# A change to a kernel

A Trainium2 kernel in Tile. Each change is traced through the code before it is run; then its result is given, and at the end why.

## The inputs

From the reference program:

~~~python
D_MODEL = 1024
BATCH = 1
SEQ = 1024
DEPTH = 1
PLE_DIM = 256
POOL_GROUPS = 4
POOL_WIDTH = D_MODEL // 2
POOL_GROUP_DIM = POOL_WIDTH // POOL_GROUPS
POOL_WINDOWS = (2, 4, 8, 16)
MAX_WINDOW = 16
LRU_WIDTH = D_MODEL
LRU_HEADS = 8
LRU_HEAD_DIM = LRU_WIDTH // LRU_HEADS
CONV_WIDTH = 4
LRU_C = 8.0
N_BRANCHES = 2
D_FF = ((8 * D_MODEL // 3 + 255) // 256) * 256
RMS_EPS = 1e-6
IN_COLS = POOL_WIDTH + 2 * LRU_WIDTH + N_BRANCHES * D_MODEL
kernel_name = "hybrid_pool_rglru_gated_block"
_drawn_inputs = setup_inputs
def setup_inputs(seed: int = 0) -> dict:
    key = jax.random.key(seed)
    ks = jax.random.split(key, 32)
    f32 = jnp.float32
    nrm = lambda k, shape, fan_in: jax.random.normal(k, shape, f32) * (fan_in ** -0.5)
    gain = lambda k, shape: 1.0 + 0.02 * jax.random.normal(k, shape, f32)
    small = lambda k, shape: 0.02 * jax.random.normal(k, shape, f32)
    u = jax.random.uniform(ks[14], (DEPTH, LRU_WIDTH), f32, 0.9, 0.999)
    s = u ** (1.0 / LRU_C)
    lru_lambda = jnp.log(s) - jnp.log1p(-s)
    return {
        "x": jax.random.normal(ks[0], (BATCH, SEQ, D_MODEL), f32),
        "p": jax.random.normal(ks[1], (DEPTH, BATCH, SEQ, PLE_DIM), f32),
        "norm1_g": gain(ks[2], (DEPTH, D_MODEL)),
        "w_in": nrm(ks[3], (DEPTH, D_MODEL, IN_COLS), D_MODEL),
        "b_gate": small(ks[4], (DEPTH, N_BRANCHES, D_MODEL)),
        "pool_w": nrm(ks[5], (DEPTH, POOL_GROUPS, POOL_GROUP_DIM, POOL_GROUP_DIM), POOL_GROUP_DIM),
        "pool_scale": 1.0 + 0.1 * jax.random.normal(ks[6], (DEPTH, POOL_WIDTH), f32),
        "pool_proj": nrm(ks[7], (DEPTH, POOL_WIDTH, D_MODEL), POOL_WIDTH),
        "conv_w": nrm(ks[8], (DEPTH, CONV_WIDTH, LRU_WIDTH), CONV_WIDTH),
        "conv_b": small(ks[9], (DEPTH, LRU_WIDTH)),
        "w_rg": nrm(ks[10], (DEPTH, LRU_HEADS, LRU_HEAD_DIM, LRU_HEAD_DIM), LRU_HEAD_DIM),
        "b_rg": small(ks[11], (DEPTH, LRU_HEADS, LRU_HEAD_DIM)),
        "w_ig": nrm(ks[12], (DEPTH, LRU_HEADS, LRU_HEAD_DIM, LRU_HEAD_DIM), LRU_HEAD_DIM),
        "b_ig": small(ks[13], (DEPTH, LRU_HEADS, LRU_HEAD_DIM)),
        "lru_lambda": lru_lambda,
        "lru_proj": nrm(ks[15], (DEPTH, LRU_WIDTH, D_MODEL), LRU_WIDTH),
        "w_out": nrm(ks[16], (DEPTH, D_MODEL, D_MODEL), D_MODEL),
        "norm2_g": gain(ks[17], (DEPTH, D_MODEL)),
        "w_ffn_in": nrm(ks[18], (DEPTH, D_MODEL, 2 * D_FF), D_MODEL),
        "w_ffn_out": nrm(ks[19], (DEPTH, D_FF, D_MODEL), D_FF),
        "ple_norm_g": gain(ks[20], (DEPTH, D_MODEL)),
        "w_ple_gate": nrm(ks[21], (DEPTH, D_MODEL, D_MODEL), D_MODEL),
        "w_ple_proj": nrm(ks[22], (DEPTH, PLE_DIM, D_MODEL), PLE_DIM),
        "final_g": gain(ks[23], (D_MODEL,)),
    }
def setup_inputs(seed=0):
    import zlib
    import numpy as np
    out = dict(_drawn_inputs(seed))
    spreads = {}
    factors = {'norm1_g': 5.045,
     'b_gate': 8.0,
     'b_rg': 8.0,
     'b_ig': 8.0,
     'norm2_g': 4.582,
     'ple_norm_g': 8.0,
     'final_g': 2.904}
    for name, (base, spread) in spreads.items():
        noise = np.random.default_rng([zlib.crc32(name.encode()), seed]).standard_normal(out[name].shape)
        drawn = base * np.exp(spread * noise) if base else spread * noise
        out[name] = __import__('jax').numpy.asarray(drawn.astype(out[name].dtype))
    for name, factor in factors.items():
        out[name] = (out[name] * factor).astype(out[name].dtype)
    return out
~~~

## The kernel

This version passes the check below.

~~~python
from collections import deque
from contextlib import ExitStack
import concourse.bass as bass
import concourse.tile as tile
from concourse import mybir
from concourse._compat import with_exitstack
F32 = mybir.dt.float32
BF16 = mybir.dt.bfloat16
F32R = mybir.dt.float32r
AF = mybir.ActivationFunctionType
ALU = mybir.AluOpType
ET = mybir.EngineType
P = 128
D = 1024
T = 1024
H = 512
KD = D // P
DFF = 2816
NJ = DFF // P
PLE = 256
KP = PLE // P
NG = 4
NH = 8
EPS = 1e-6
LRU_C = 8.0
NA = 51
NWARM = 10
NFIRST = 4
NHOLD = 4
CHUNKS = ((0, 3), (3, 7), (7, 11))
AHEAD = 3
LOADS = 2
RATE = 0.5
C_G1, C_BG, C_PS, C_CW, C_CB, C_BR, C_BI, C_LAM, C_G2, C_G3, C_GF = (
    0, 8, 24, 28, 60, 68, 76, 84, 92, 100, 108)
NCONST = 116
PRODUCT = {1: ("A11", "B11", "A"), 2: ("A12", "B21", "B"), 3: ("S4", "B22", "C"),
           4: ("A22", "T4", "A"), 5: ("S1", "T1", "C"), 6: ("S2", "T2", "A"), 7: ("S3", "T3", "A")}
class Unit:
    def __init__(self, wops, emit, post=None, pre=None, us=2.7):
        self.wops, self.emit, self.post, self.pre, self.us = wops, emit, post, pre, us
        self.ahead, self.loads = AHEAD, LOADS
        self.early = None
@with_exitstack
def hybrid_block(ctx: ExitStack, tc: tile.TileContext, xT, pT, vec, w_in, w_rgig, w_pool,
                 w_pproj, w_lru, w_out, w_fin, w_fout, w_pg, w_pp, outT):
    nc = tc.nc
    act, dve, pool, pe = nc.scalar, nc.vector, nc.gpsimd, nc.tensor
    cp = ctx.enter_context(tc.tile_pool(name="cp", bufs=1))
    ap_ = ctx.enter_context(tc.tile_pool(name="ap", bufs=1))
    dp = ctx.enter_context(tc.tile_pool(name="dp", bufs=1, space=bass.MemoryType.DRAM))
    pp = ctx.enter_context(tc.tile_pool(name="pp", bufs=8, space=bass.MemoryType.PSUM))
    ctx.enter_context(tc.manual_schedule(engines={ET.PE, ET.SP, ET.DVE, ET.Activation, ET.Pool}))
    def at(name, dt=F32):
        return ap_.tile([P, T], dt, name=name, tag="a", bufs=NA)
    def ps():
        return pp.tile([P, H], F32, name="ps", tag="ps")
    def spill(name):
        return dp.tile([P, T], F32, name=name, tag=name)
    LOW, HIGH = slice(0, H), slice(H, T)
    def store(out, x):
        pool.dma_start(out, x)
    warm = cp.tile([P, H], BF16, name="warm")
    dve.memset(warm, 1.0)
    wps = ps()
    for _ in range(NWARM):
        pe.matmul(wps, warm[:, :P], warm, start=True, stop=True)
    cv = cp.tile([P, NCONST], F32, name="cv")
    mean = cp.tile([P, 1], F32, name="mean")
    pool.memset(mean, 1.0 / D)
    ident = cp.tile([P, P], F32, name="ident")
    pool.memset(ident, 1.0)
    pool.affine_select(ident, ident, pattern=[[-1, P]], compare_op=ALU.is_equal, fill=0.0, base=0,
                       channel_multiplier=1)
    icnt = cp.tile([P, 16], F32, name="icnt")
    for t in range(16):
        pool.memset(icnt[:, t:t + 1], 1.0 / (t + 1))
    def col(base, i):
        return cv[:, base + i:base + i + 1]
    def hi(op, x):
        act.copy(op[:, :x.shape[1]], x)
    def lo(op, x):
        n = x.shape[1]
        dve.tensor_tensor(op[:, H:H + n], x, op[:, :n].bitcast(F32), ALU.subtract)
    def split(x, name):
        ops = at(name, F32R), at(name, F32R)
        for op, s in zip(ops, (LOW, HIGH)):
            hi(op, x[:, s])
        for op, s in zip(ops, (LOW, HIGH)):
            lo(op, x[:, s])
        return ops
    def split_scaled(x, scale, name):
        ops = at(name, F32R), at(name, F32R)
        for op, s in zip(ops, (LOW, HIGH)):
            act.activation(op[:, :H], x[:, s], AF.Copy, scale=scale)
        for op, s in zip(ops, (LOW, HIGH)):
            dve.scalar_tensor_tensor(op[:, H:], x[:, s], scale, op[:, :H].bitcast(F32), ALU.mult,
                                     ALU.subtract)
        return ops
    class Raw:
        def __init__(self, src):
            self.src, self.tile = src, None
        def load(self):
            if self.tile is None:
                n = self.src.shape[-1]
                self.tile = at("wr")
                nc.sync.dma_start(self.tile[:, :n], self.src)
    class Direct:
        def __init__(self, raw, a, b):
            self.raw, self.a, self.b = raw, a, b
        def load(self):
            self.raw.load()
        def first(self):
            self.x = self.raw.tile[:, self.a:self.b]
            self.op = at("w", F32R)
            hi(self.op, self.x)
        def second(self):
            lo(self.op, self.x)
            del self.x
    class PairOf:
        def __init__(self, src1, src2, shared, j):
            self.r1, self.r2 = Raw(src1), Raw(src2)
            self.shared, self.j = shared, j
            self.n = src1.shape[-1] // 2
        def place(self, name):
            n = self.n
            if name == "S2":
                t = self.shared[self.j // 2]
                return t[:, :n] if self.j % 2 == 0 else t[:, H:H + n]
            r, right = {"A11": (self.r1, 0), "S3": (self.r1, 0), "A12": (self.r1, 1), "S4": (self.r1, 1),
                        "A21": (self.r2, 0), "S1": (self.r2, 0), "A22": (self.r2, 1)}[name]
            return r.tile[:, right * n:(right + 1) * n]
        def operand(self, name):
            if name == "S2" and self.j // 2 not in self.shared:
                self.shared[self.j // 2] = at("s2")
            for f, out, a, b in {"S1": ((dve.tensor_sub, "S3", "A11", "A21"),
                                        (dve.tensor_add, "S1", "A21", "A22")),
                                 "S2": ((dve.tensor_sub, "S2", "A22", "S3"),),
                                 "S4": ((dve.tensor_sub, "S4", "A12", "S2"),)}.get(name, ()):
                f(self.place(out), self.place(a), self.place(b))
            return at("w", F32R), self.place(name)
    class Sum:
        def __init__(self, pair, name):
            self.pair, self.name = pair, name
        def load(self):
            if self.name in ("A11", "A12"):
                self.pair.r1.load()
            else:
                self.pair.r2.load()
        def first(self):
            self.op, self.x = self.pair.operand(self.name)
            hi(self.op, self.x)
        def second(self):
            lo(self.op, self.x)
            del self.x
    def mm3(bank, wop, c, xop, first, last, more=False):
        a, b = wop[:, c * P:(c + 1) * P], wop[:, H + c * P:H + (c + 1) * P]
        pe.matmul(bank, a, xop[:, :H], start=first, stop=False, skip_group_check=more)
        pe.matmul(bank, a, xop[:, H:], start=False, stop=False, skip_group_check=more)
        pe.matmul(bank, b, xop[:, :H], start=False, stop=last, skip_group_check=more)
    def mm6(banks, wop, c, xops, first, last):
        a, b = wop[:, c * P:(c + 1) * P], wop[:, H + c * P:H + (c + 1) * P]
        for w, s, f, e in ((a, LOW, first, False), (a, HIGH, False, False), (b, LOW, False, last)):
            for bank, xop in zip(banks, xops):
                pe.matmul(bank, w, xop[:, s], start=f, stop=e)
    background = deque()
    have = set()
    credit = [0.0]
    def step(g):
        try:
            return next(g)
        except StopIteration:
            background.remove(g)
            return 0.0
    def run_background(us):
        credit[0] = min(credit[0] + us, 3.0)
        waiting = []
        while credit[0] > 0:
            g = next((g for g in list(background)[:2] if g not in waiting), None)
            if g is None:
                return
            cost = step(g)
            if cost is None:
                waiting.append(g)
            else:
                credit[0] -= cost
                if g in background and len(background) > 1 and background[0] is g:
                    background[0], background[1] = background[1], background[0]
    def force(*keys):
        while any(k not in have for k in keys):
            assert background or inserted, keys
            for g in list(background)[:2]:
                step(g)
            while inserted:
                u = inserted.popleft()
                u.emit()
                u.post()
    def finish(g):
        for _ in g:
            pass
    units = []
    inserted = deque()
    def drive():
        wseq, place = [], {}
        for u in units:
            for w in u.wops:
                if id(w) not in place:
                    place[id(w)] = len(wseq)
                    wseq.append(w)
        loaded = made = done = 0
        at_w = -1
        before = None
        def after():
            if before is not None and before.post is not None:
                before.post()
        for u in units:
            while inserted:
                after()
                before = inserted.popleft()
                before.emit()
            after()
            before = u
            if u.early is not None:
                u.early()
            for w in u.wops:
                at_w = max(at_w, place[id(w)])
            last = min(at_w + u.ahead, len(wseq) - 1)
            while loaded < len(wseq) and loaded <= last + 1 + u.loads:
                wseq[loaded].load()
                loaded += 1
            while done < made and done <= last:
                wseq[done].second()
                done += 1
            while made < len(wseq) and made <= last + 1:
                wseq[made].first()
                made += 1
            while done <= at_w:
                wseq[done].second()
                done += 1
            if u.pre is not None:
                u.pre()
            run_background(u.us * RATE)
            u.emit()
        after()
    def add_square(x, ss, first):
        if first:
            act.activation(ss, x, AF.Square)
        else:
            sq = at("sq")
            act.activation(sq, x, AF.Square)
            dve.tensor_add(ss, ss, sq)
    class Rstd:
        def __init__(self, ss, t0=0, t1=T):
            self.ss, self.t0, self.t1, self.n = ss, t0, t1, (t1 - t0) // P
        def sums(self, last=None):
            n = self.n
            m = ps()
            for i in range(n):
                t = self.t0 + i * P
                pe.matmul(m[:, i:i + 1], self.ss[:, t:t + P], mean, start=True, stop=last is None)
                if last is not None:
                    pe.matmul(m[:, i:i + 1], last[:, i * P:(i + 1) * P], mean, start=False, stop=True)
            sm = cp.tile([P, 3, 8], F32, name="sm", tag="sm", bufs=3)
            v, r, t = (sm[:, i, :n] for i in range(3))
            dve.tensor_scalar(v, m[:, :n], EPS, None, ALU.add)
            act.activation(t, v, AF.Sqrt)
            dve.reciprocal(r, t)
            dve.tensor_mul(t, r, r)
            dve.tensor_mul(t, t, v)
            dve.tensor_scalar(t, t, -0.5, 1.5, ALU.mult, ALU.add)
            dve.tensor_mul(r, r, t)
            self.v, self.r = v, r
        def spread(self, r=None, keep=True):
            r = self.r if r is None else r
            rep = at("rstd") if keep else None
            for b in range(0, self.n, 4):
                bank = ps()
                n = min(4, self.n - b)
                for i in range(n):
                    pe.matmul(bank[:, i * P:(i + 1) * P],
                              r[:, b + i:b + i + 1].broadcast_to([P, P]), ident, start=True, stop=True)
                if not keep:
                    return bank
                act.copy(rep[:, self.t0 + b * P:self.t0 + (b + n) * P], bank[:, :n * P])
            return rep
    class Acts:
        def __init__(self, nk=4):
            self.op, self.a, self.b, self.done, self.nk = {}, {}, {}, set(), nk
            self.steps = [(n, k, s) for n in ORDER for k, s in
                          [(0, 0)] + [p for k in range(1, nk) for p in ((k, 0), (k - 1, 1))] + [(nk - 1, 1)]]
        def source(self, name, k):
            t = (self.b if name in ("B21", "B22") else self.a)[k]
            return t[:, HIGH if name in ("B22", "T3") else LOW]
        def run(self, name, k, second):
            if (name, k, second) in self.done:
                return
            self.done.add((name, k, second))
            x = self.source(name, k)
            if second:
                lo(self.op[name, k], x)
                return
            a = self.a[k]
            if name == "T1":
                dve.tensor_sub(x, a[:, HIGH], x)
            elif name == "T2":
                b = self.b[k]
                dve.tensor_sub(x, b[:, HIGH], x)
                dve.tensor_sub(a[:, HIGH], b[:, HIGH], a[:, HIGH])
            elif name == "T4":
                dve.tensor_sub(x, self.b[k][:, LOW], x)
            self.op[name, k] = at("x" + name, F32R)
            hi(self.op[name, k], x)
        def make(self, name, part=1.0):
            mine = [s for s in self.steps if s[0] == name]
            for s in mine[:-int(-len(mine) * part // 1)]:
                self.run(*s)
    ORDER = ("B11", "T1", "T2", "B21", "T3", "B22", "T4")
    QS = (1, 5, 6, 2, 7, 3, 4)
    def strassen(acts, pairs, out_of, pre=None, nk=4, last=None, groups=None):
        ws = []
        banks = {}
        outs = {}
        n = len(pairs)
        groups = groups or [3] + [2] * ((n - 6) // 2) + [3]
        for size in groups:
            shared = {}
            ws += [PairOf(*p, shared, j) for j, p in enumerate(pairs[len(ws):len(ws) + size])]
        def unit(i, q, where, j, size):
            wname, xname, bname = PRODUCT[q]
            w = Sum(ws[i], wname)
            def emit():
                if (i, bname) not in banks:
                    banks[i, bname] = ps()
                bank = banks[i, bname]
                first = q in (1, 2, 5)
                for k in range(nk):
                    mm3(bank, w.op, k, acts.op[xname, k], first and k == 0, k == nk - 1,
                        not first)
            def post():
                if i not in outs:
                    outs[i] = out_of(i)
                outs[i](q, banks[i, bname])
            u = Unit([w], emit, post, us=0.68 * nk)
            if pre is not None and where == 0:
                u.pre = lambda: pre(q, j, size)
            elif last is not None and where == len(groups) - 1:
                u.pre = lambda: last(q, j, size)
            return u
        i = 0
        for where, size in enumerate(groups):
            units.extend(unit(i + j, q, where, j, size) for q in QS for j in range(size))
            i += size
    def some_operands(acts, k, names):
        for name in names:
            if name == "T2":
                acts.run("T1", k, 0)
                acts.run("T1", k, 1)
            acts.run(name, k, 0)
            yield {"T1": 0.7, "T2": 1.4, "T4": 0.7}.get(name, 0.1)
            yield None
            acts.run(name, k, 1)
            yield 0.7
    def prepare(acts):
        def pre(q, j, size):
            at_q = QS.index(q)
            if j == 0:
                acts.make(ORDER[at_q])
            if at_q + 1 < len(ORDER):
                acts.make(ORDER[at_q + 1], part=(j + 1) / size)
        return pre
    class Plain:
        def __init__(self, then1, then2):
            self.then = then1, then2
            self.z, self.left = None, {2, 3}
        def __call__(self, q, bank):
            if self.z is None:
                self.z = at("z"), at("z")
            self.left.discard(q)
            z1, z2 = self.z
            if q == 1:
                act.copy(z1[:, LOW], bank)
            elif q == 2:
                dve.tensor_add(z1[:, LOW], z1[:, LOW], bank)
            elif q == 6:
                act.copy(z1[:, HIGH], bank)
            elif q == 3:
                dve.tensor_add(z1[:, HIGH], z1[:, HIGH], bank)
            elif q == 5:
                act.copy(z2[:, HIGH], bank)
            elif q == 7:
                dve.tensor_add(z2[:, HIGH], z2[:, HIGH], bank)
            else:
                act.copy(z2[:, LOW], bank)
                self.then[1](z2)
            if q in (2, 3) and not self.left:
                self.then[0](z1)
    ps_raw = [at("pr") for _ in range(KP)]
    xk = [at("x") for _ in range(KD)]
    wpp_ops = [Direct(Raw(w_pp[m]), 0, PLE) for m in range(KD)]
    act.dma_start(cv, vec)
    for k in range(KD):
        nc.sync.dma_start(xk[k], xT[k])
    for k in range(KP):
        nc.sync.dma_start(ps_raw[k], pT[k])
        wpp_ops[k].load()
    for k in range(KP, KD):
        wpp_ops[k].load()
    ss1 = at("ss")
    for k in range(KD):
        add_square(xk[k], ss1, k == 0)
    pops = [(at("p", F32R), at("p", F32R)) for _ in ps_raw]
    for k in range(KP):
        for i in (0, 1):
            for f in (hi, lo):
                f(pops[k][i], ps_raw[k][:, (LOW, HIGH)[i]])
        wpp_ops[k].first()
        wpp_ops[k].second()
    for w in wpp_ops[KP:]:
        w.first()
        w.second()
    e_spill = [spill(f"e{m}") for m in range(KD)]
    norm1 = Rstd(ss1)
    state = {}
    def ple_unit(m):
        banks = []
        w = wpp_ops[m]
        def emit():
            if m == 0:
                norm1.sums()
            banks.extend((ps(), ps()))
            for k in range(KP):
                if k == 1 and m == 2:
                    state["rstd1"] = norm1.spread()
                for bank, xop in zip(banks, pops[k]):
                    mm3(bank, w.op, k, xop, k == 0, k == KP - 1)
        def post():
            e = at("e")
            act.copy(e[:, LOW], banks[0])
            act.copy(e[:, HIGH], banks[1])
            store(e_spill[m], e)
        u = Unit([], emit, post)
        if m < 2:
            u.ahead, u.loads = -2, 6
        else:
            u.ahead = min(2 * m - 4, AHEAD)
        return u
    beside = [ple_unit(m) for m in range(NFIRST, KD)]
    for m in range(NFIRST):
        units.append(ple_unit(m))
    xa = Acts()
    def normed(x, g):
        dve.scalar_tensor_tensor(x, x, g, state["rstd1"], ALU.mult, ALU.mult)
    prepare_x = prepare(xa)
    def pre_z(q, j, size):
        if q == 1 and j:
            for k in (2 * j - 2, 2 * j - 1):
                normed(xk[4 + k], col(C_G1, 4 + k))
                xa.b[k] = xk[4 + k]
        prepare_x(q, j, size)
        if q == 4:
            have.add("xa")
    sc = cp.tile([P, 8, NH], F32, name="sc")
    e_, d_, s_, s2, acc, mx, nsp, psp = (sc[:, i, :] for i in range(8))
    def softplus():
        while "xa" not in have:
            yield None
        lam = cv[:, C_LAM:C_LAM + NH]
        act.activation(e_, lam, AF.Abs)
        act.activation(e_, e_, AF.Exp, scale=-1.0)
        pool.tensor_scalar(d_, e_, 2.0, None, ALU.add)
        yield None
        dve.reciprocal(d_, d_)
        pool.tensor_mul(s_, e_, d_)
        pool.tensor_mul(s2, s_, s_)
        pool.tensor_scalar(acc, s2, 1.0 / 17, 1.0 / 15, ALU.mult, ALU.add)
        for q in (13, 11, 9, 7, 5, 3, 1):
            pool.tensor_mul(acc, acc, s2)
            pool.tensor_scalar(acc, acc, 1.0 / q, None, ALU.add)
        pool.tensor_mul(acc, acc, s_)
        pool.tensor_scalar(mx, lam, -1.0, 0.0, ALU.mult, ALU.max)
        pool.tensor_add(acc, acc, acc)
        pool.tensor_add(acc, acc, mx)
        pool.tensor_scalar(nsp, acc, -LRU_C, None, ALU.mult)
        pool.tensor_scalar(psp, acc, LRU_C, None, ALU.mult)
        yield 0.4
    def kept_operands(a, b, out, k, key):
        acts = Acts(1)
        acts.a[0], acts.b[0] = a, b
        for name in ORDER:
            acts.run(name, 0, 0)
            yield {"T1": 0.7, "T2": 1.4, "T4": 0.7}.get(name, 0.1)
            yield None
            acts.run(name, 0, 1)
            store(out[name, k], acts.op.pop((name, 0)).bitcast(F32))
            yield 0.7
        have.add((key, k))
    class Loaded:
        def __init__(self, src, key, k0, n, order, begin, step):
            self.src, self.key, self.k0, self.op = src, key, k0, {}
            self.order, self.begin, self.step, self.units = order, begin, step, 0
        def load_some(self, every=False):
            n = len(self.order) if every else int((self.units - self.begin) / self.step) + 1
            self.units += 1
            for name, k in self.order[len(self.op):max(n, 0)]:
                force((self.key, self.k0 + k))
                self.op[name, k] = at("l" + name, F32R)
                nc.sync.dma_start(self.op[name, k].bitcast(F32), self.src[name, self.k0 + k])
    gl_spill = [spill(f"gl{c}") for c in range(NH)]
    y_spill = [spill(f"y{c}") for c in range(NH)]
    g_spill = [spill(f"g{i}") for i in range(16)]
    m_spill = [spill(f"mx{i}") for i in range(NG)]
    def chain(c, z):
        while "xa" not in have:
            yield None
        if c % 2:
            for _ in range(5):
                yield None
        xc = at("xc")
        act.activation(xc, z, AF.Identity, scale=col(C_CW, 3 * NH + c), bias=col(C_CB, c))
        yield None
        for j in (2, 1, 0):
            d = 3 - j
            dve.scalar_tensor_tensor(xc[:, d:], z[:, :T - d], col(C_CW, j * NH + c), xc[:, d:],
                                     ALU.mult, ALU.add)
            if j == 2:
                wr = at("wrg")[:, :2 * P]
                nc.sync.dma_start(wr, w_rgig[c])
            yield 1.3
        w = at("wrgo", F32R)
        xo = {0: at("xc0", F32R)}
        hi(w, wr)
        hi(xo[0], xc[:, LOW])
        yield None
        lo(w, wr)
        lo(xo[0], xc[:, LOW])
        yield 1.1
        r, ig = at("r"), at("ig")
        def half(h):
            banks = []
            def emit():
                banks.extend((ps(), ps()))
                for i in (0, 1):
                    mm3(banks[i], w, i, xo[h], True, True)
            def post():
                s = (LOW, HIGH)[h]
                act.activation(r[:, s], banks[0], AF.Sigmoid, bias=col(C_BR, c))
                act.activation(ig[:, s], banks[1], AF.Sigmoid, bias=col(C_BI, c))
                have.add(("rg", c, h))
            return Unit([], emit, post)
        yield None
        inserted.append(half(0))
        xo[1] = at("xc1", F32R)
        hi(xo[1], xc[:, HIGH])
        yield None
        lo(xo[1], xc[:, HIGH])
        yield 0.7
        yield None
        inserted.append(half(1))
        while ("rg", c, 1) not in have:
            yield None
        th, q = at("th"), at("q")
        act.activation(th, r, AF.Tanh, scale=psp[:, c:c + 1])
        act.activation(r, r, AF.Exp, scale=nsp[:, c:c + 1])
        act.activation(q, r, AF.Square)
        dve.tensor_mul(ig, ig, xc)
        yield 1.2
        yield None
        dve.scalar_tensor_tensor(th, q, 1.0, th, ALU.add, ALU.mult)
        dve.tensor_scalar(th, th, 0.0, None, ALU.max)
        yield 1.9
        act.activation(th, th, AF.Sqrt)
        pool.memset(th[:, 0:1], 1.0)
        while ("gl", c) not in have:
            yield None
        gl = at("gl")
        nc.sync.dma_start(gl, gl_spill[c])
        yield None
        dve.tensor_mul(ig, ig, th)
        yield 1.2
        dve.tensor_tensor_scan(ig, r, ig, 0.0, ALU.mult, ALU.add)
        yield 2.3
        dve.tensor_mul(ig, ig, gl)
        yield 1.2
        store(y_spill[c], ig)
        have.add(("y", c))
    wpo = {}
    def pooling(gi, z):
        while "xa" not in have:
            yield None
        w = 2 << gi
        cur = z
        for i in range(gi + 1):
            d = 1 << i
            nxt = at("ws")
            pool.tensor_copy(nxt[:, :d], cur[:, :d])
            dve.tensor_add(nxt[:, d:], cur[:, d:], cur[:, :T - d])
            cur = nxt
            yield 1.3
        wr = at("wrp")[:, :P]
        nc.sync.dma_start(wr, w_pool[:, gi * P:(gi + 1) * P])
        dve.tensor_mul(cur[:, :w], cur[:, :w], icnt[:, :w])
        dve.tensor_sub(cur[:, :w], cur[:, :w], z[:, :w])
        dve.scalar_tensor_tensor(cur[:, w:], cur[:, w:], 1.0 / w, z[:, w:], ALU.mult, ALU.subtract)
        yield 1.6
        wo = at("wpo", F32R)
        xo = {0: at("pl0", F32R)}
        hi(wo, wr)
        hi(xo[0], cur[:, LOW])
        yield None
        lo(wo, wr)
        lo(xo[0], cur[:, LOW])
        yield 0.9
        mx_ = at("mx")
        def half(h):
            bank = []
            def emit():
                bank.append(ps())
                mm3(bank[0], wo, 0, xo[h], True, True)
            def post():
                act.activation(mx_[:, (LOW, HIGH)[h]], bank[0], AF.Copy, scale=col(C_PS, gi))
                if h == 1:
                    store(m_spill[gi], mx_)
                    have.add(("mx", gi))
            return Unit([], emit, post)
        yield None
        inserted.append(half(0))
        xo[1] = at("pl1", F32R)
        hi(xo[1], cur[:, HIGH])
        yield None
        lo(xo[1], cur[:, HIGH])
        yield 0.7
        yield None
        inserted.append(half(1))
        yield 0.1
    ZP, ZL, ZG, ZS = 0, 4, 12, 20
    def then(i):
        def lru(z):
            background.append(chain(i - ZL, z))
            if i == ZL + NH - 1:
                background.append(begin_mixed())
        def pool_(z):
            background.append(pooling(i, z))
        def gelu(z):
            act.activation(z, z, AF.Gelu_apprx_tanh)
            store(gl_spill[i - ZG], z)
            have.add(("gl", i - ZG))
        def gate(z):
            act.activation(z, z, AF.Sigmoid, bias=col(C_BG, i - ZS))
            store(g_spill[i - ZS], z)
        return gate if i >= ZS else gelu if i >= ZG else lru if i >= ZL else pool_
    zs = []
    rest = [(ZS + i, ZS + i + 1) for i in range(0, 16, 2)]
    rest[1:1] = [(ZP, ZP + 1)]
    rest[3:3] = [(ZP + 2, ZP + 3)]
    for c in range(0, NH, 2):
        zs += [(ZL + c, ZL + c + 1), (ZG + c, ZG + c + 1)] + rest[:2]
        rest = rest[2:]
    zs += rest
    background.append(softplus())
    def last_z(q, j, size):
        if q == 6:
            have.add("free")
    strassen(xa, [(w_in[a], w_in[b]) for a, b in zs],
             lambda i: Plain(then(zs[i][0]), then(zs[i][1])), pre_z, last=last_z)
    def early():
        for k in range(4):
            normed(xk[k], col(C_G1, k))
            xa.a[k] = xk[k]
            xa.run("B11", k, 0)
            if k:
                xa.run("B11", k - 1, 1)
        xa.run("B11", 3, 1)
    units[NFIRST].early = early
    for i, u in enumerate(beside):
        units.insert(NFIRST + 1 + 2 * i, u)
    def plain(srcs, nk, xs_of, done, pre=None, side=1, order=None):
        order = order or range(nk)
        mine = {}
        for m, src in enumerate(srcs):
            raws = Raw(src)
            banks = {}
            parts = [(a, min(a + 4, nk)) for a in range(0, nk, 4)]
            for a, b in parts:
                w = Direct(raws, a * P, b * P)
                def emit(m=m, w=w, a=a, b=b, banks=banks):
                    if a == 0:
                        banks[m] = ps(), ps()
                    xs = xs_of()
                    for k in order[a:b]:
                        mm6(banks[m], w.op, k % 4, xs[k], k == order[0], k == order[-1])
                def post(m=m, b=b, banks=banks):
                    if b == nk:
                        done(m, banks[m])
                def before(m=m, a=a):
                    if pre is not None:
                        pre(m, a)
                mine[m, a] = Unit([w], emit, post, before, us=1.36 * (b - a))
        seq = [(m, a) for a, b in parts for m in range(side)]
        seq += [(m, a) for m in range(side, len(srcs)) for a, b in parts]
        units.extend(mine[i] for i in seq)
    mixed, ys = {}, {}
    t0 = {}
    gate_of = {}
    def load_gate(i):
        gate_of[i] = at("g")
        nc.sync.dma_start(gate_of[i], g_spill[i])
    def reload(src, into, key, name):
        x = at(name)
        nc.sync.dma_start(x, src)
        yield None
        yield None
        ops = into[key] = at(name, F32R), at(name, F32R)
        hi(ops[0], x[:, LOW])
        hi(ops[1], x[:, HIGH])
        yield None
        lo(ops[0], x[:, LOW])
        lo(ops[1], x[:, HIGH])
        have.add((name, "op", key))
        yield 1.4
    def begin_mixed():
        while "free" not in have or any(("mx", g) not in have for g in range(NG)):
            yield None
        for gi in range(NG):
            background.append(reload(m_spill[gi], mixed, gi, "mx"))
        load_gate(0)
    def pre_pproj(m, a):
        if m == 0:
            force(*[("y", c) for c in range(NH)], *[("mx", "op", g) for g in range(NG)])
            for c in range(NH):
                background.append(reload(y_spill[c], ys, c, "y"))
        if m + 1 < KD:
            load_gate(m + 1)
    def done_pproj(m, banks):
        g = gate_of.pop(m)
        for b, s in zip(banks, (LOW, HIGH)):
            dve.tensor_mul(g[:, s], g[:, s], b)
        t0[m] = g
    plain([w_pproj[m] for m in range(KD)], NG, lambda: mixed, done_pproj, pre_pproj)
    ms = {}
    def pre_lru(m, a):
        if m == 0 and a == 0:
            force(*[("y", "op", c) for c in range(4)])
            load_gate(8)
        if m == 0 and a == 4:
            force(*[("y", "op", c) for c in range(4, NH)])
        if a == 0 and m + 1 < KD:
            load_gate(8 + m + 1)
    def done_lru(m, banks):
        g = gate_of.pop(8 + m)
        for b, s in zip(banks, (LOW, HIGH)):
            dve.tensor_mul(g[:, s], g[:, s], b)
        dve.tensor_add(g, g, t0.pop(m))
        ms[m] = split(g, "m")
    plain([w_lru[m] for m in range(KD)], KD, lambda: ys, done_lru, pre_lru, 2)
    h_spill = [spill(f"h{m}") for m in range(KD)]
    va = Acts()
    xr = {}
    def load_xr(m):
        xr[m] = at("xr")
        nc.sync.dma_start(xr[m], xT[m])
    def pre_out(m, a):
        if a == 0:
            if m == 0:
                state["ss2"] = at("ss")
                state["rep1"] = norm1.spread()
                load_xr(0)
            if m + 1 < KD:
                load_xr(m + 1)
    def residual(m):
        def then(z):
            h = xr.pop(m)
            for b, s in zip(z, (LOW, HIGH)):
                dve.tensor_add(h[:, s], h[:, s], b)
            store(h_spill[m], h)
            v = at("v")
            dve.scalar_tensor_tensor(v, h, col(C_G2, m), state["rep1"], ALU.mult, ALU.mult)
            if m % 2 == 0:
                va.a[m // 2] = v
                background.append(some_operands(va, m // 2, ("B11", "T1")))
            else:
                va.b[m // 2] = v
                background.append(some_operands(va, m // 2, ("T2",)))
            add_square(h, state["ss2"], m == 0)
            if m == KD - 1:
                state["norm2"] = Rstd(state["ss2"])
        return then
    plain([w_out[m] for m in range(KD)], KD, lambda: ms, lambda m, banks: residual(m)(banks), pre_out, 2)
    f_spill = [spill(f"f{j}") for j in range(NJ)]
    prepare_v = prepare(va)
    def pre_fin(q, j, size):
        prepare_v(q, j, size)
        if q == 5 and j == 0:
            state["norm2"].sums()
            n2 = state["norm2"]
            ratio = cp.tile([P, 8], F32, name="ratio")
            dve.reciprocal(ratio, norm1.r)
            dve.tensor_mul(ratio, ratio, n2.r)
            state["ratio"] = ratio
        if q == 7 and j == 0:
            state["rep2"] = state["norm2"].spread(state["ratio"])
        if q == 4:
            have.add("va")
    class Gated:
        def __init__(self, j):
            self.j, self.g, self.u, self.left = j, None, None, 7
        def __call__(self, q, bank):
            if self.g is None:
                self.g, self.u = at("fg"), at("fu")
            g, u = self.g, self.u
            if q == 1:
                act.copy(g[:, LOW], bank)
            elif q == 2:
                dve.tensor_add(g[:, LOW], g[:, LOW], bank)
            elif q == 6:
                act.copy(g[:, HIGH], bank)
            elif q == 3:
                dve.tensor_add(g[:, HIGH], g[:, HIGH], bank)
            elif q == 5:
                act.copy(u[:, HIGH], bank)
            elif q == 7:
                dve.tensor_add(u[:, HIGH], u[:, HIGH], bank)
            else:
                dve.tensor_mul(u[:, LOW], bank, state["rep2"][:, LOW])
            self.left -= 1
            if not self.left:
                background.append(self.last())
        def last(self):
            while "va" not in have:
                yield None
            rep, g, u = state["rep2"], self.g, self.u
            dve.tensor_mul(g, g, rep)
            act.activation(g, g, AF.Silu)
            dve.tensor_mul(u[:, HIGH], u[:, HIGH], rep[:, HIGH])
            yield 1.9
            yield None
            dve.tensor_mul(u, u, g)
            f_tile[self.j] = u
            yield 1.2
            if self.j % 2:
                k = self.j // 2
                background.append(kept_operands(f_tile.pop(2 * k), f_tile.pop(2 * k + 1), f_spill, k, "f"))
    f_tile = {}
    f_spill = {(n, k): dp.tile([P, T], F32, name=f"f{n}_{k}", tag=f"f{n}_{k}")
               for n in ORDER for k in range(NJ // 2)}
    hs, v2 = {}, {}
    class Residual:
        def __init__(self, c, i):
            self.c, self.i, self.left = c, i, [4, 3]
            if c == 0:
                for m in (2 * i, 2 * i + 1):
                    hs[m] = at("h")
            elif c == 1:
                self.h = at("hr"), at("hr")
                for m, h in zip((2 * i, 2 * i + 1), self.h):
                    nc.sync.dma_start(h, h_spill[m])
        def __call__(self, q, bank):
            h = hs[2 * self.i], hs[2 * self.i + 1]
            for t, s in {1: ((0, LOW),), 2: ((0, LOW),), 6: ((0, HIGH),), 3: ((0, HIGH),),
                         5: ((1, HIGH),), 7: ((1, HIGH),), 4: ((1, LOW),)}[q]:
                if self.c == 0 and q in (1, 5, 6, 4):
                    act.copy(h[t][:, s], bank)
                else:
                    dve.tensor_add(h[t][:, s], h[t][:, s], bank)
                self.left[t] -= 1
                if not self.left[t] and self.c == 1:
                    dve.tensor_add(h[t], h[t], self.h[t])
                if not self.left[t] and self.c == len(CHUNKS) - 1:
                    complete.append(2 * self.i + t)
                    if "room" in have:
                        some_v2()
    complete = deque()
    def some_v2():
        while complete:
            done_fout(complete.popleft())
    def done_fout(m):
        if "ss3" not in state:
            state["ss3"] = at("ss")
            first = True
        else:
            first = False
        v2[m] = split_scaled(hs[m], col(C_G3, m), "v2")
        add_square(hs[m], state["ss3"], first)
    chunks = [Loaded(f_spill, "f", k0, k1 - k0, [(n, k) for n in ORDER for k in range(k1 - k0)],
                     4 if k0 == 0 else 3, 1.1 if k0 == 0 else 0.8) for k0, k1 in CHUNKS]
    def next_chunk(c):
        def last(q, j, size):
            if c < len(CHUNKS):
                chunks[c].load_some()
                return
            if q == QS[3]:
                have.add("room")
            if "room" in have and complete:
                done_fout(complete.popleft())
        return last
    strassen(va, [(w_fin[j], w_fin[NJ + j]) for j in range(NJ)], Gated, pre_fin,
             last=next_chunk(0))
    for c, (k0, k1) in enumerate(CHUNKS):
        def pre_fout(q, j, size, c=c):
            chunks[c].load_some()
        strassen(chunks[c], [(w_fout[2 * i, :, k0 * 2 * P:k1 * 2 * P],
                              w_fout[2 * i + 1, :, k0 * 2 * P:k1 * 2 * P]) for i in range(KD // 2)],
                 lambda i, c=c: Residual(c, i), pre_fout, k1 - k0, next_chunk(c + 1), [2, 2])
    def run_all():
        while background:
            for g in list(background)[:2]:
                step(g)
    es = {}
    def load_e(m):
        es[m] = at("e")
        nc.sync.dma_start(es[m], e_spill[m])
    def ple_gate(m, s, bank, ss, last=False):
        hm = hs[m][:, s]
        g = state["gp"] = at("pg")
        g = g[:, :H]
        dve.tensor_mul(g, bank, state["rstd3"][:, s])
        act.activation(g, g, AF.Sigmoid)
        some()
        dve.tensor_mul(g, g, es[m][:, s])
        dve.tensor_add(hm, hm, g)
        if m == 0:
            act.activation(ss[:, s], hm, AF.Square)
        else:
            sq = at("sq")[:, :H]
            act.activation(sq, hm, AF.Square)
            some()
            if last:
                return sq
            dve.tensor_add(ss[:, s], ss[:, s], sq)
    def put_out(rstd4, m, s):
        hm = hs[m][:, s]
        dve.scalar_tensor_tensor(hm, hm, col(C_GF, m), rstd4, ALU.mult, ALU.mult)
        nc.sync.dma_start(outT[m, :, s], hm)
    todo = deque()
    def some():
        if todo:
            put_out(*todo.popleft())
    def pre_pg(m, a):
        if m == 0 and a == 0:
            run_all()
            state["ss4"] = at("ss4")
            load_e(0)
            load_e(1)
        elif a == 0 and m + 1 < KD:
            load_e(m + 1)
        if m == 0 and a == 4:
            state["norm3"] = Rstd(state["ss3"])
            state["norm3"].sums()
    def done_pg(m, banks):
        if "rstd3" not in state:
            state["rstd3"] = state["norm3"].spread()
        for b, s in zip(banks, (LOW, HIGH)):
            ple_gate(m, s, b, state["ss4"])
    plain([w_pg[m] for m in range(KD - NHOLD)], KD, lambda: v2, done_pg, pre_pg, 3,
          (0, 1, 2, 3, 4, 6, 5, 7))
    tails = {}
    for m in range(KD - NHOLD, KD):
        r = Raw(w_pg[m])
        tails[m] = Direct(r, 0, H), Direct(r, H, T)
    halves = {}
    for p, s in enumerate((LOW, HIGH)):
        for m in range(KD - NHOLD, KD):
            bank = []
            def emit(p=p, m=m, bank=bank):
                bank.append(ps())
                for k in range(KD):
                    if p == 1 and m == KD - NHOLD and k == 5:
                        halves[0] = Rstd(state["ss4"], 0, H)
                        halves[0].sums()
                    mm3(bank[0], tails[m][k // 4].op, k % 4, v2[k][p], k == 0, k == KD - 1)
                if p == 1 and m == KD - NHOLD:
                    rep = halves[0].spread(keep=False)
                    todo.extend((rep, i, LOW) for i in range(KD))
            def post(p=p, m=m, s=s, bank=bank):
                end = p == 1 and m == KD - 1
                sq = ple_gate(m, s, bank[0], state["ss4"], end)
                if not end:
                    some()
                    return
                while todo:
                    some()
                n4 = Rstd(state["ss4"], H, T)
                n4.sums(sq)
                rep = n4.spread(keep=False)
                for i in range(KD):
                    put_out(rep, i, HIGH)
            def pre(p=p, m=m):
                if p == 0 and m + 1 < KD:
                    load_e(m + 1)
            units.append(Unit(list(tails[m]), emit, post, pre, us=5.4))
    drive()
def kernel(**inputs):
    import numpy as np
    import concourse.bacc as bacc
    from concourse.bass_utils import run_bass_kernel_spmd
    a = {k: np.asarray(v) for k, v in inputs.items()}
    def cols(v):
        return v.reshape(-1, P).T
    def tiles(w):
        k, m = w.shape
        return np.ascontiguousarray(
            w.reshape(k // P, P, m // P, P).transpose(2, 1, 0, 3)).reshape(m // P, P, k)
    vec = np.concatenate([
        cols(a["norm1_g"][0]), cols(a["b_gate"][0].reshape(-1)), cols(a["pool_scale"][0]),
        cols(a["conv_w"][0].reshape(-1)), cols(a["conv_b"][0]), cols(a["b_rg"][0].reshape(-1)),
        cols(a["b_ig"][0].reshape(-1)), cols(a["lru_lambda"][0]), cols(a["norm2_g"][0]),
        cols(a["ple_norm_g"][0]), cols(a["final_g"])], axis=1)
    def pairs(w):
        return w.reshape(KD // 2, 2, P, -1).transpose(1, 0, 2, 3).reshape(D, -1)
    blocks = [2 * k + i for k0, k1 in CHUNKS for i in (0, 1) for k in range(k0, k1)]
    arrays = {
        "xT": a["x"][0].T.reshape(KD, P, T),
        "pT": a["p"][0, 0].T.reshape(KP, P, T),
        "vec": vec,
        "w_in": tiles(a["w_in"][0]),
        "w_rgig": np.concatenate([a["w_rg"][0], a["w_ig"][0]], axis=2),
        "w_pool": a["pool_w"][0].transpose(1, 0, 2).reshape(P, NG * P),
        "w_pproj": tiles(a["pool_proj"][0]),
        "w_lru": tiles(a["lru_proj"][0]),
        "w_out": tiles(a["w_out"][0]),
        "w_fin": tiles(pairs(a["w_ffn_in"][0])),
        "w_fout": tiles(a["w_ffn_out"][0].reshape(NJ, P, D)[blocks].reshape(DFF, D)),
        "w_pg": tiles(a["w_ple_gate"][0]),
        "w_pp": tiles(a["w_ple_proj"][0]),
    }
    arrays = {k: np.ascontiguousarray(v) for k, v in arrays.items()}
    nc = bacc.Bacc("TRN2", target_bir_lowering=False, num_devices=1)
    args = [nc.dram_tensor(k, v.shape, F32, kind="ExternalInput").ap() for k, v in arrays.items()]
    args.append(nc.dram_tensor("outT", (KD, P, T), F32, kind="ExternalOutput").ap())
    with tile.TileContext(nc) as tc:
        hybrid_block(tc, *args)
    r = run_bass_kernel_spmd(nc, [arrays], core_ids=[0])
    got = np.asarray(r.results[0]["outT"])
    return np.ascontiguousarray(got.reshape(D, T).T).reshape(1, T, D)
~~~

## The check

Each version is built for the chip and then run in the instruction-level simulator with its race detector on. The run must end, and the outputs must be finite and agree with the reference within bounds. A version can fail by a data race, a semaphore race, a deadlock, NaN or inf, wrong values, a read of memory that it has not written, or a refusal by the build. The simulator fills memory that was never written with NaN and refuses most reads of bytes that still belong to an earlier tile. Tile gives a tile its slot at its first write; tiles of one tag take their slots in the order in which the code first writes them, while other ready work may be reordered; a deadlock over slots is found when the kernel is built.

## Change 1, to the kernel above

~~~diff
--- before.py
+++ after.py
@@ -717,6 +717,15 @@
         lo(ops[1], x[:, HIGH])
         have.add((name, "op", key))
         yield 1.4
+    ya = Acts()
+    def reload_pair(k):
+        t = at("y"), at("y")
+        for i in (0, 1):
+            nc.sync.dma_start(t[i], y_spill[2 * k + i])
+        yield None
+        yield None
+        ya.a[k], ya.b[k] = t
+        yield from some_operands(ya, k, ORDER[:5])
     def begin_mixed():
         while "free" not in have or any(("mx", g) not in have for g in range(NG)):
             yield None
@@ -726,32 +735,44 @@
     def pre_pproj(m, a):
         if m == 0:
             force(*[("y", c) for c in range(NH)], *[("mx", "op", g) for g in range(NG)])
-            for c in range(NH):
-                background.append(reload(y_spill[c], ys, c, "y"))
+            for k in range(NH // 2):
+                background.append(reload_pair(k))
         if m + 1 < KD:
             load_gate(m + 1)
     def done_pproj(m, banks):
         g = gate_of.pop(m)
         for b, s in zip(banks, (LOW, HIGH)):
             dve.tensor_mul(g[:, s], g[:, s], b)
-        t0[m] = g
+        store(t_spill[m], g)
+    t_spill = [spill(f"t{m}") for m in range(KD)]
     plain([w_pproj[m] for m in range(KD)], NG, lambda: mixed, done_pproj, pre_pproj)
     ms = {}
-    def pre_lru(m, a):
-        if m == 0 and a == 0:
-            force(*[("y", "op", c) for c in range(4)])
-            load_gate(8)
-        if m == 0 and a == 4:
-            force(*[("y", "op", c) for c in range(4, NH)])
-        if a == 0 and m + 1 < KD:
-            load_gate(8 + m + 1)
-    def done_lru(m, banks):
-        g = gate_of.pop(8 + m)
-        for b, s in zip(banks, (LOW, HIGH)):
-            dve.tensor_mul(g[:, s], g[:, s], b)
-        dve.tensor_add(g, g, t0.pop(m))
-        ms[m] = split(g, "m")
-    plain([w_lru[m] for m in range(KD)], KD, lambda: ys, done_lru, pre_lru, 2)
+    prepare_y = prepare(ya)
+    def gates_of_group(m0):
+        def pre(q, j, size):
+            i = QS.index(q)
+            if m0 == 0:
+                if i == 0 and j == 0:
+                    while len(ya.b) < NH // 2:
+                        for g in list(background)[:2]:
+                            step(g)
+                prepare_y(q, j, size)
+            if j == 0 and i in (2, 3, 4, 5):
+                m = m0 + {2: 0, 3: 2, 4: 1, 5: 3}[i]
+                load_gate(8 + m)
+                t0[m] = at("t")
+                nc.sync.dma_start(t0[m], t_spill[m])
+        return pre
+    def merge(m):
+        def then(z):
+            g = gate_of.pop(8 + m)
+            dve.tensor_mul(g, g, z)
+            dve.tensor_add(g, g, t0.pop(m))
+            ms[m] = split(g, "m")
+        return then
+    strassen(ya, [(w_lru[2 * i], w_lru[2 * i + 1]) for i in range(KD // 2)],
+             lambda i: Plain(merge(2 * i), merge(2 * i + 1)), gates_of_group(0),
+             last=gates_of_group(4), groups=[2, 2])
     h_spill = [spill(f"h{m}") for m in range(KD)]
     va = Acts()
     xr = {}
@@ -784,7 +805,8 @@
             if m == KD - 1:
                 state["norm2"] = Rstd(state["ss2"])
         return then
-    plain([w_out[m] for m in range(KD)], KD, lambda: ms, lambda m, banks: residual(m)(banks), pre_out, 2)
+    plain([w_out[m] for m in range(KD)], KD, lambda: ms, lambda m, banks: residual(m)(banks), pre_out, 2,
+          (0, 1, 2, 3, 4, 6, 5, 7))
     f_spill = [spill(f"f{j}") for j in range(NJ)]
     prepare_v = prepare(va)
     def pre_fin(q, j, size):
@@ -1015,7 +1037,7 @@
         "w_rgig": np.concatenate([a["w_rg"][0], a["w_ig"][0]], axis=2),
         "w_pool": a["pool_w"][0].transpose(1, 0, 2).reshape(P, NG * P),
         "w_pproj": tiles(a["pool_proj"][0]),
-        "w_lru": tiles(a["lru_proj"][0]),
+        "w_lru": tiles(pairs(a["lru_proj"][0])),
         "w_out": tiles(a["w_out"][0]),
         "w_fin": tiles(pairs(a["w_ffn_in"][0])),
         "w_fout": tiles(a["w_ffn_out"][0].reshape(NJ, P, D)[blocks].reshape(DFF, D)),
~~~

### Trace

**Step 1, the hunks in order.**
- `ya = Acts()` and `reload_pair(k)`: two "a"-tag tiles per pair, read from `y_spill[2k]` and `y_spill[2k+1]`, then five of the seven Strassen operands made in the background.
- `pre_pproj`: four `reload_pair` tasks replace eight `reload` tasks.
- `done_pproj`: the gated tile goes to DRAM `t_spill[m]` instead of staying in `t0`.
- The LRU projection: `strassen(ya, ...)` with groups [2, 2], `gates_of_group`, `merge`. It touches the `ps` banks, `z`, `g`, `t`, `w`, `wr` and `s2` tiles.
- `w_out`: k order (0,1,2,3,4,6,5,7).
- Host: `w_lru` through `pairs`.

**Step 2, layout.** `pairs` reshapes rows to (4,2,128,·) and puts the parity first, so the k tiles come as 0,2,4,6,1,3,5,7. `tiles` then gives each `w_lru[m]` 1024 columns, n = 512. The left half meets `ya.a[k]` = y[2k] and the right half meets `ya.b[k]` = y[2k+1], from `ya.a[k], ya.b[k] = t`. For k = 0 this is y0,y1; for k = 3, y6,y7. The contraction index agrees. Pair i holds output tiles 2i and 2i+1, and `merge(2 * i), merge(2 * i + 1)` takes z1 and z2 in that order.

**Step 3, are the in-place operand updates safe when the background is only part-way?** `while len(ya.b) < NH // 2` waits only for the loads in code. `run` skips anything in `self.done`. Each generator goes first, then second, per name, in `ORDER`. Unit q1 j=0 calls `make("B11")` in full before any part of T1, and the last j of each stage completes the next name. T1 overwrites a LOW only after B11's `lo`. T2 reads T1 and writes bH-aH into a HIGH. B21 and B22 read b, which is never altered. T4 uses b LOW and the T2 value. A name finished early by `make` is skipped by the generator. The loop cannot spin on an empty queue, since the four tasks stay in `background` until each has set its `ya.b`.

**Step 4, who writes the DRAM bytes?** `y_spill[c]` is stored before `have.add(("y", c))`, and `pre_pproj` forces all eight. `t_spill[m]` is stored in the post of pproj m; the last post, m = 7, runs in `after()` at Strassen unit 0, while the first `t_spill` read is at i = 2. These are tracked tiles, so the loads wait on the stores' completion. `t_spill` is bound before any unit runs.

**Step 5, gates against merges.** With m0 = 0: i=2 loads m 0, i=3 loads m 2, i=4 loads m 1, i=5 loads m 3. `Plain` calls then[0] at q=3, giving merge(0) and then merge(2); q=4 gives merge(1) and then merge(3). All four are loaded before use. The second group is `where == 1`, which takes the `last` branch with m0 = 4: tiles 4,6,5,7. Both halves are written first: z1 LOW by q1,q2 and HIGH by q6,q3; z2 HIGH by q5,q7 and LOW by q4.

**Step 6, PSUM.** A group of two holds A, B and C per pair, six of eight banks. Starts are q in (1,2,5), each on its own bank's first product. Products 6, 7, 4 continue A and 3 continues C. Reads of running sums sit in posts before the next product is emitted. After unit 13's post no old bank is needed, and the next group opens. One accumulation lives in each bank, so no `first_mm` clears another's bits, the danger the Trainium skill's PSUM page describes.

**Step 7, do the "a" slots run out?** The limit is NA = 51. Number group 0's units 0 to 13. Weight operands are made to at_w+4 and loads reach at_w+6.

Unit 9: operands 24, y 8, z 4, g and t 6, weight ops 5 (9..13), raws 3 (the old A22 of j=1, new r1 twice). Sum 50.

Unit 10, weights: loading index 16 gives ops 10..13 = 4 and raws 4, total 24+8+4+6+8 = 50. `second(13)` frees one; `first(14)` returns to 50. In `pre`, T4 has eight steps and part 0.5 runs four: k0, k1 first, k0 second, k2 first. b0, b1, b2 and a0 die. That leaves operands 27, y 4, z 4, g/t 6, ops 5, raws 3 = 49. Then the fourth gate and t arrive: 51, exactly the limit.

Unit 11: op 10 has died, 50. merge(0): the multiply ends z1, the add ends t, 48; `split` adds two, 50; g ends, 49. Loading index 17 gives 50, `first(15)` gives 51. Then T4's (1,1) frees a1, (3,0) frees b3 before its operand is taken, and the rest fall to 48.

**Step 8, is anything else live there?** `rstd1` ended with the last `normed`; `rep1` and `ss2` begin in `pre_out`; `mixed` ended with pproj; chain tiles ended with the forced y. s2 is last read by `S4` at units 6 and 7. So 51 stands, with each release earlier in program order than the write that needs it.

**Step 9, the other peaks.** Unit 8: 23+8+4+6+5+3 = 49. Unit 14: operands 28, ms 8, ops 5, raws 4, s2 1 = 46, and operands then die four per stage. Late pproj: at most y and operands 28, mixed 8, gates 3, weights 9 = 48. The second group's unit at i=5 is far below. No overrun appears.

**Step 10, weights and `w_out`.** S1 needs A11, loaded two indices before; A11's `second` precedes S1's `first` by the done/made lag of one. In `w_out`, `order[a:b]` for a = 4 is 4,6,5,7; `k % 4` picks weight columns 0,2,1,3 and `xs[k]` matches. Start is at k = 0, stop at k = 7. ms[7] is traced in unit 27's post, before `w_out` begins, and the order 4,6,5,7 follows the merge order.

**Step 11, legality and precision.** `dve.tensor_mul(g, g, z)` uses SBUF tiles at partition 0. Operands are F32R splits as elsewhere. Strassen's sums add some rounding on fp32 values with three-product splits, small beside ordinary bounds.

**Step 12, weighing.** No fault was found. The riskiest new access is the fourth `t0[m] = at("t")` at q3 j=0, which takes slot 51 of 51; it is closed by T4's part 0.5 having freed b0, b1, b2 and a0 first. A miscount by one could mean a slot deadlock. The forecast is a pass.

Verdict before the run: it passes the check (chance of passing: 82 in 100).

### Result

The version passed the check. It also gave the right result on a Trainium2 chip.

## Why change 1 passed

A near version deadlocked:

~~~text
DeadlockException: Deadlock detected!
Tile wr_4132 (needed by I-4133, InstDMACopy from kernel.py::107) is waiting for a slot of tag 'a' of pool 'ap' (bufs=51); all of that tag's slots are held by g_3237, g_3597, g_3640, g_3675, g_3714, g_3757, g_3802, g_3837, g_4026, g_4067, g_4117, w_4063, w_4085, w_4108, wr_3797, wr_4105, xB11_3677, xB11_3679, xB11_3927, xB11_3929, xB21_3841, xB21_3843, xB21_4024, xB21_4044, xB22_4110, xB22_4112, xB22_4115, xT1_3719, xT1_3722, xT1_3934, xT1_3957, xT2_3763, xT2_3767, xT2_3982, xT2_4003, xT3_3880, xT3_3882, xT3_4065, xT3_4087, y_3599, y_3600, y_3603, y_3604, y_3919, y_3920, y_3923, y_3924, z_3949, [cut]
[cut]
~~~

From that version to this one:

~~~diff
--- before.py
+++ after.py
@@ -744,5 +744,6 @@
         for b, s in zip(banks, (LOW, HIGH)):
             dve.tensor_mul(g[:, s], g[:, s], b)
-        t0[m] = g
+        store(t_spill[m], g)
+    t_spill = [spill(f"t{m}") for m in range(KD)]
     plain([w_pproj[m] for m in range(KD)], NG, lambda: mixed, done_pproj, pre_pproj)
     ms = {}
@@ -758,5 +759,8 @@
                 prepare_y(q, j, size)
             if j == 0 and i in (2, 3, 4, 5):
-                load_gate(8 + m0 + {2: 0, 3: 2, 4: 1, 5: 3}[i])
+                m = m0 + {2: 0, 3: 2, 4: 1, 5: 3}[i]
+                load_gate(8 + m)
+                t0[m] = at("t")
+                nc.sync.dma_start(t0[m], t_spill[m])
         return pre
     def merge(m):
~~~

The tight place in this change is the `a` tag (51 slots) during the LRU Strassen. `store(t_spill[m], g)` drops the eight gated tiles, and `t0[m] = at("t")` brings each back only beside its gate.

The near version keeps them with `t0[m] = g`. Its message lists eleven g tiles: eight kept and three reloaded gates, the last being g_4117. With 3 w, 2 wr, 23 operands (three of them xB22) and 8 y, plus z_3949 and three cut names, likely the other z tiles, that makes 51. wr_4132 is then likely the load that unit 9 (product 7, second pair) issues. Unit 9's own operand and one old raw are already free, because PE and DVE can run on.

The same moment in this version holds three t tiles instead of eight: 46. Its own program-order peak comes at unit 10, product 3. T4's first half has ended b0, b1, b2 and a0, leaving 27 operands, 4 y, 4 z, 6 gates and t, 5 weight operands and 3 raws, 49. The last gate and t make 51. Unit 11 reaches 51 again at `first(15)`. Each later allocation follows a release. The slot rule comes from the message and the stated check.

The trace in hindsight. The forecast was right. Step 7 decided it: its counts of 50 at unit 9, 49 and then 51 at unit 10, and 50, 49 and 51 at unit 11 recount the same. Steps 8 and 9 stand as upper counts. Step 11 rests on a guess, "small beside ordinary bounds", since the bounds are not printed; the simulator and the chip result settle it for these inputs. The result also settles the doubt in step 12 about a slot deadlock at slot 51. The near message supports the method: its 51 holders fit the same sequence with eight kept g tiles in place of three t tiles.

To carry over. When a change keeps more operands live in a shared-tag pool, sum the live tiles unit by unit in first-write order, including weight look-ahead. Check whether results parked for a later merge are held across the peak or spilled and reloaded beside their use.
